# A change to a kernel

A Trainium2 kernel in Tile. Each change is traced through the code before it is run; then its result is given, and at the end why.

## The inputs

From the reference program:

~~~python
D_MODEL = 1024
BATCH = 1
SEQ = 2048
DEPTH = 1
CTX_LEN = 256
GRID_W = 64
D_CONV = D_MODEL
CONV_K = 3
D_LSTM = D_MODEL
N_HEADS = 8
HEAD_DIM = D_LSTM // N_HEADS
CHUNK = 64
EPS = 1e-6
F_BIAS_LO = 3.0
F_BIAS_HI = 6.0
STATE_COLS = 3 * D_LSTM + 4 * N_HEADS
N_IN = STATE_COLS + 2 * D_LSTM + 4 * D_CONV + 2 * D_MODEL
kernel_name = "hybrid_conv_mlstm_prefix_block"
_drawn_inputs = setup_inputs
def setup_inputs(seed: int = 0) -> dict:
    key = jax.random.key(seed)
    ks = jax.random.split(key, 17)
    nrm = lambda k, shape, s: jax.random.normal(k, shape, jnp.float32) * s
    b_in = nrm(ks[8], (DEPTH, N_IN), 0.02)
    f_bias = jnp.linspace(F_BIAS_LO, F_BIAS_HI, N_HEADS, dtype=jnp.float32)
    og = 3 * D_LSTM
    b_in = b_in.at[:, og + N_HEADS:og + 2 * N_HEADS].add(f_bias)
    b_in = b_in.at[:, og + 3 * N_HEADS:og + 4 * N_HEADS].add(f_bias)
    return {
        "x": nrm(ks[0], (BATCH, SEQ, D_MODEL), 1.0),
        "c": nrm(ks[1], (BATCH, D_MODEL), 1.0),
        "ctx": nrm(ks[2], (BATCH, CTX_LEN, D_MODEL), 1.0),
        "c_ctx": nrm(ks[3], (D_MODEL,), 1.0),
        "w_ada": nrm(ks[4], (DEPTH, D_MODEL, 3 * D_MODEL), 0.5 * D_MODEL ** -0.5),
        "b_ada": nrm(ks[5], (DEPTH, 3 * D_MODEL), 0.02),
        "g_norm": 1.0 + nrm(ks[6], (DEPTH, D_MODEL), 0.02),
        "w_in": nrm(ks[7], (DEPTH, D_MODEL, N_IN), D_MODEL ** -0.5),
        "b_in": b_in,
        "w_conv": nrm(ks[9], (DEPTH, CONV_K, D_CONV), CONV_K ** -0.5),
        "b_conv": nrm(ks[10], (DEPTH, D_CONV), 0.02),
        "g_head": 1.0 + nrm(ks[11], (DEPTH, D_LSTM), 0.02),
        "w_pa": nrm(ks[12], (DEPTH, D_CONV, D_MODEL), D_CONV ** -0.5),
        "w_pb": nrm(ks[13], (DEPTH, D_LSTM, D_MODEL), D_LSTM ** -0.5),
        "w_out": nrm(ks[14], (DEPTH, D_MODEL, D_MODEL), D_MODEL ** -0.5),
        "b_out": nrm(ks[15], (DEPTH, D_MODEL), 0.02),
        "g_final": 1.0 + nrm(ks[16], (D_MODEL,), 0.02),
    }
def setup_inputs(seed=0):
    import zlib
    import numpy as np
    out = dict(_drawn_inputs(seed))
    spreads = {}
    factors = {'ctx': 55.024,
     'c_ctx': 63.592,
     'b_ada': 3.985,
     'g_norm': 8.0,
     'b_conv': 200.0,
     'g_head': 200.0,
     'b_out': 200.0,
     'g_final': 21.858,
     'w_pb': 5.897}
    for name, (base, spread) in spreads.items():
        noise = np.random.default_rng([zlib.crc32(name.encode()), seed]).standard_normal(out[name].shape)
        drawn = base * np.exp(spread * noise) if base else spread * noise
        out[name] = __import__('jax').numpy.asarray(drawn.astype(out[name].dtype))
    for name, factor in factors.items():
        out[name] = (out[name] * factor).astype(out[name].dtype)
    return out
~~~

## The kernel

This version passes the check below. Parts that the changes do not touch are left out, as marked.

~~~python
from contextlib import ExitStack
import concourse.bass as bass
import concourse.tile as tile
from concourse import mybir
from concourse.masks import make_identity
from concourse._compat import with_exitstack
F32 = mybir.dt.float32
FR = mybir.dt.float32r
BF = mybir.dt.bfloat16
AF = mybir.ActivationFunctionType
OP = mybir.AluOpType
PSUM = bass.MemoryType.PSUM
DRAM = bass.MemoryType.DRAM
P = 128
D = 1024
NK = 8
L = 2048
T = 1024
NC = T // P
LC = 256
NH = 8
# ... lines 22 to 24 left out
C_Q, C_K, C_V, C_G = 0, 1024, 2048, 3072
C_O, C_ZB, C_BA, C_CA, C_XA, C_ZA, C_GA, C_GB = [3104 + 1024 * i for i in range(8)]
class _Part:
    def __init__(self, owner, part):
        self.owner, self.part = owner, part
# ... lines 30 to 32 left out
def hybrid_kernel(ctx: ExitStack, tc, x, c, ctxt, c_ctx, w_ada, b_ada, g_norm, w_in, b_in,
# ... lines 34 to 36 left out
    ctxt = ctxt[0]
    w_ada = w_ada[0]
    w_in = w_in[0]
    w_pa, w_pb, w_out = w_pa[0], w_pb[0], w_out[0]
    out = out[0]
    cp = ctx.enter_context(tc.tile_pool(name="cp", bufs=1))
    rp = ctx.enter_context(tc.tile_pool(name="rp", bufs=1))
    wp = ctx.enter_context(tc.tile_pool(name="wp", bufs=2))
    tp = ctx.enter_context(tc.tile_pool(name="tp", bufs=2))
    pd = ctx.enter_context(tc.tile_pool(name="pd", bufs=3, space=PSUM))
    pm = ctx.enter_context(tc.tile_pool(name="pm", bufs=1, space=PSUM))
    dp = ctx.enter_context(tc.tile_pool(name="dp", bufs=1, space=DRAM))
    ctx.enter_context(tc.manual_schedule(engines={mybir.EngineType.PE}))
    W2 = (512, 512)
    S2 = [slice(0, 512), slice(512, 1024)]
    uid = [0]
    def nm(s):
        uid[0] += 1
        return f"{s}_{uid[0]}"
    def reg(r, i, shape, dt=F32):
        return rp.tile(shape, dt, tag=f"r{r}_{i}", name=nm(f"r{r}_{i}"))
    def r3():
        return rp.tile([P, 8, T], F32, tag="big", name=nm("big"))
    def t2k(shape=None, dt=F32):
        return tp.tile(shape or [P, 512], dt, tag="t2k", name=nm("t2k"), bufs=3)
    def dense_ps():
        return pd.tile([P, 512], F32, tag="pd", name=nm("pd"))
    def small_ps(shape=None):
        return pm.tile(shape or [P, 512], F32, tag="pa", name=nm("pa"), bufs=2)
    ld = nc.sync
    def drain(g):
        for _ in g:
            pass
    def gap(n):
        for _ in range(n):
            yield
    def chain(*gs):
        for g in gs:
            yield from g
    def inter(bg, fg, ratio):
        acc = 0.0
        for _ in fg:
            acc += ratio
            while acc >= 1.0:
                acc -= 1.0
                next(bg, None)
    def mix(bg, fg, ratio):
        inter(bg, fg, ratio)
        drain(bg)
    bi = b_in[0]
    vec0 = tp.tile([16, P], F32, tag="hf", name="vec0", bufs=1)
    for r0, src in ((0, c[0]), (8, c_ctx)):
        ld.dma_start(vec0[r0:r0 + 8, :], src.rearrange("(r q) -> r q", q=P))
    ident = cp.tile([P, P], F32, name="ident")
# ... lines 91 to 93 left out
    zero = cp.tile([P, 16], F32, name="zero")
# ... lines 95 to 105 left out
    nc.vector.tensor_tensor(sel, ident[0:64, 0:32], ident[0:64, 32:64], op=OP.add)
    vec1 = t2k([P, P])
    nc.gpsimd.memset(vec1, 0.0)
    for r0, n, src in [(88, 8, g_norm[0]), (0, 24, bi[0:3072]), (24, 64, bi[3104:11296])]:
        nc.gpsimd.dma_start(vec1[r0:r0 + n, :], src.rearrange("(r q) -> r q", q=P))
    vec2 = t2k([P, P])
# ... lines 112 to 114 left out
    for r0, n, src in rows2:
        nc.gpsimd.dma_start(vec2[r0:r0 + n, :], src.rearrange("(r q) -> r q", q=P))
    gbias = cp.tile([P, 32], F32, name="gbias")
    nc.gpsimd.dma_start(gbias, bass.AP(tensor=bi.tensor, offset=bi.offset + C_G, ap=[[0, P], [1, 32]]))
    pv = small_ps()
    nc.tensor.transpose(pv[:, 0:16], vec0, ident[0:16, 0:16])
    sc_t = cp.tile([P, 16], F32, name="sc_t")
    sc = cp.tile([P, 16], F32, name="sc")
# ... lines 123 to 152 stand in the diff
            cols1 = cp.tile([P, 96], F32, name="cols1")
            nc.vector.tensor_copy(cols1, pv[:, 0:96])
# ... lines 155 to 168 stand in the diff
    nc.vector.tensor_tensor(gsc, gsc, b_(cols1[:, 88:96]), op=OP.mult)
    nc.vector.tensor_tensor(shift, adac[:, 0:8, 0:2], b_(cols2[:, 0:8]), op=OP.add)
    hcols = cp.tile([P, 88], F32, name="hcols")
    nc.vector.tensor_scalar(hcols, cols1[:, 0:88], 0.5, None, op0=OP.mult)
    qcols = cp.tile([P, 8], F32, name="qcols")
    nc.vector.tensor_scalar(qcols, cols1[:, 0:8], QS, None, op0=OP.mult)
    ghq = cp.tile([P, 8], F32, name="ghq")
    nc.vector.tensor_scalar(ghq, cols2[:, 56:64], 0.25, None, op0=OP.mult)
    def bcol(col):
        j = col // P if col < C_G else 24 + (col - C_O) // P
        return cols1[:, j:j + 1]
    def hcol(col):
        j = col // P if col < C_G else 24 + (col - C_O) // P
        return hcols[:, j:j + 1]
    hxd = dp.tile([NK, P, T], F32, name="hxd")
    hxsd = dp.tile([2, NK, P, T], F32, name="hxsd")
    def rstd(dst, ss, n):
# ... lines 186 to 225 stand in the diff
        cols = [(j, n, sum(widths[:j])) for j, n in enumerate(widths)]
        for grp in ([cols] if by_k else [[c_] for c_ in cols]):
            pss = [dense_ps() for _ in grp]
            for k in range(NK):
                for pi, (ww, xx) in enumerate(((wh, xh), (wh, xl), (wl, xh))):
# ... lines 231 to 245 stand in the diff
            nc.vector.tensor_copy(gw[:, :, 64 + 16 * b:80 + 16 * b], zero[:, None, :].to_broadcast([P, NK, 16]))
        split(gw[:, :, 0:32], gw[:, :, 32:64], g32)
        return gw
    def gates(key, gw, xs, widths, nch):
        n = 8 * nch
        pg = small_ps()
        o = 0
        for w in widths:
            ps = dense_ps()
            for k in range(NK):
# ... lines 256 to 270 stand in the diff
        fg = tp.tile([P, 2, 8, nch], F32, tag="gtmp", name=nm("fg"), bufs=3)
        for d in range(2):
            for t, dst in ((0, ig), (1, fg)):
                b0 = d * 16 + t * 8
                nc.vector.tensor_tensor(dst[:, d], pgv[:, d, t], gbias[:, b0:b0 + 8, None].to_broadcast([P, 8, nch]),
                                        op=OP.add)
        e = tp.tile([P, 2, 8, nch], F32, tag="gtmp", name=nm("e"), bufs=3)
        fl, el = [t.rearrange("p d h c -> p (d h c)") for t in (fg, e)]
        nc.vector.scalar_tensor_tensor(el, fl, -1.0, fl, op0=OP.mult, op1=OP.max)
# ... lines 280 to 286 stand in the diff
            pb = small_ps()
            nc.tensor.matmul(pb[:, 0:n], tri[d], fgf, start=True, stop=True)
            nc.tensor.matmul(pb[:, n:2 * n], ones, fgf, start=True, stop=True)
            bb = tp.tile([P, 2, n], F32, tag="bb", name=nm("bb"), bufs=3)
            nc.scalar.copy(bb.rearrange("p a n -> p (a n)"), pb[:, 0:2 * n])
# ... lines 292 to 298 stand in the diff
            nc.tensor.transpose(pt[0:n, 0:P], res[d]["a"], ident)
            ar = tp.tile([64, P], F32, tag="ar", name=nm("ar"), bufs=1)
            nc.scalar.copy(ar[0:n, :], pt[0:n, 0:P])
            cm = tp.tile([64, P], F32, tag="cm", name=nm("cm"), bufs=3)
            if d == 0:
                nc.vector.tensor_tensor_scan(cm[0:n, :], ar[0:n, :], ar[0:n, :], -BIG, op0=OP.max, op1=OP.max)
            else:
# ... lines 306 to 312 stand in the diff
            pt = small_ps()
            nc.tensor.transpose(pt[:, 0:n], am.to_broadcast([n, P]), ident[0:n, 0:n])
            amb = tp.tile([P, n], F32, tag="amb", name=nm("amb"), bufs=3)
            nc.scalar.copy(amb, pt[:, 0:n])
            res[d].update(cm=cm, amb=amb)
        gt[key] = res
        yield
    mcarry = []
    for d in range(2):
        t = cp.tile([P, 8], F32, name=f"mcarry{d}")
        nc.vector.memset(t, 0.0)
        mcarry.append(t)
    def gate_finish(key, d, half):
        g = gt[key][d]
        n, nch = g["n"], g["nch"]
        mp = tp.tile([P, 8, nch], F32, tag="gtmp", name=nm("mp"), bufs=3)
        ml = tp.tile([P, 8, nch], F32, tag="gtmp", name=nm("ml"), bufs=3)
# ... lines 330 to 333 left out
        for i, ch in enumerate(order):
            nxt = mp[:, :, order[i + 1]] if i + 1 < nch else mcarry[d]
            nc.vector.tensor_tensor(ml[:, :, ch], mp[:, :, ch], amb[:, :, ch], op=OP.max)
            nc.vector.tensor_tensor(nxt, ml[:, :, ch], bl[:, :, ch], op=OP.add)
        mpf = mp.rearrange("p h c -> p (h c)")
        mlf = ml.rearrange("p h c -> p (h c)")
        dec = cp.tile([P, n], F32, name=nm("dec"))
        nc.vector.tensor_tensor(dec, mpf, mlf, op=OP.subtract)
        nc.scalar.activation(dec, dec, AF.Exp)
        wk = cp.tile([P, n], F32, name=nm("wk"))
        nc.vector.tensor_tensor(wk, g["a"], mlf, op=OP.subtract)
        nc.scalar.activation(wk, wk, AF.Exp)
# ... lines 346 to 352 stand in the diff
        nc.vector.tensor_copy(mpc, pt[0:n, 0:1])
        mr = g["cm"]
        nc.vector.tensor_scalar(mr, g["cm"], mpc, None, op0=OP.max)
        wr = tp.tile([64, P], F32, tag="ar", name=nm("wr"), bufs=1)
# ... lines 357 to 363 stand in the diff
        nc.vector.tensor_tensor(em, pt[:, 0:n], g["bb"][:, 0, :], op=OP.add)
        nc.scalar.activation(em, em, AF.Exp, scale=-1.0)
        g["em"] = em
        yield
    ktd = dp.tile([NH, P, T], F32, name="ktd")
    ktokd = dp.tile([NH, P, NC, P], F32, name="ktokd")
    vtokd = dp.tile([NH, P, NC, 129], F32, name="vtokd")
    cbd = dp.tile([NH, P, NC, 129], F32, name="cbd")
    std = [dp.tile([NH, P, 129], F32, name=f"std{d}") for d in range(2)]
    def tok_tiles(src, dst, c0, m):
        pt = small_ps()
        for i in range(m):
            nc.tensor.transpose(pt[:, i * P:(i + 1) * P], src[:, (c0 + i) * P:(c0 + i + 1) * P], ident)
            yield
        nc.scalar.copy(dst[:, c0:c0 + m, 0:P], pt[:, 0:m * P].rearrange("p (c d) -> p c d", d=P))
    def update(new, old, ktok, vtok, wk, dec, tag="pu"):
        vw = tp.tile([P, 129], F32, tag="vw", name=nm("vw"))
        nc.gpsimd.tensor_scalar(vw, vtok, wk, None, op0=OP.mult)
        pu = pm.tile([P, 129], F32, tag=tag, name=nm(tag), bufs=1 if tag == "pu" else 2)
        nc.tensor.matmul(pu, ktok, vw, start=True, stop=True)
        if old is None:
            nc.vector.tensor_copy(new, pu)
        else:
            nc.vector.scalar_tensor_tensor(new, old, dec, pu, op0=OP.mult, op1=OP.add)
    def cstate():
        return tp.tile([P, 129], F32, tag="cst", name=nm("cst"), bufs=3)
    def bwd_step(g, h, ch, ktok, vtok, cb, new=None, tag="pu"):
        j = h * NC + ch
        update(cb[:, ch - 1, :] if new is None else new, cb[:, ch, :], ktok[:, ch, :], vtok[:, ch, :],
               g["wk"][:, j:j + 1], g["dec"][:, j:j + 1], tag)
    def to_sb(dst, col, eng=None):
        def evac(j, ps, s):
            nc.scalar.activation(dst[:, s], ps, AF.Identity, bias=bcol(col))
        return evac
# ... lines 398 to 404 stand in the diff
            res.append(t)
        res.append(cx)
    def b1_scan(h, R, res):
        kT, vT, cx = res
        tkc = reg(R, 14, [P, 2, 2, 129])
        ktc, vtc = tkc[:, 0, :, 0:P], tkc[:, 1]
        ktok = reg(R, 7 + h % 2, [P, NC, P])
        vtok = reg(R, 9 + h % 2, [P, NC, 129])
        cb = reg(R, 11, [P, NC, 129])
        nc.gpsimd.memset(vtc[:, :, P:P + 1], 1.0)
        nc.gpsimd.memset(vtok[:, :, P:P + 1], 1.0)
        yield from tok_tiles(cx[:, 0, :], ktc, 0, 2)
        yield from tok_tiles(cx[:, 1, :], vtc, 0, 2)
        def ctx_scan(d):
            g = gt["C"][d]
            order = (0, 1) if d == 0 else (1, 0)
            mid = cstate()
            j = h * 2 + order[0]
            update(mid, None, ktc[:, order[0], :], vtc[:, order[0], :], g["wk"][:, j:j + 1], None, "pn")
            yield
            fin = cstate() if d == 0 else cb[:, NC - 1, :]
            j = h * 2 + order[1]
            update(fin, mid, ktc[:, order[1], :], vtc[:, order[1], :], g["wk"][:, j:j + 1], g["dec"][:, j:j + 1], "pn")
            yield
# ... lines 429 to 436 stand in the diff
        for ch in range(7, 3, -1):
            bwd_step(g, h, ch, ktok, vtok, cb, None, "pn")
            yield
            next(rest)
            yield
# ... lines 442 to 448 stand in the diff
            yield
        fin = cstate()
        bwd_step(g, h, 0, ktok, vtok, cb, fin, "pn")
        yield
        ld.dma_start(std[1][h], fin)
        ld.dma_start(ktd[h], kT)
        ld.dma_start(ktokd[h], ktok)
        ld.dma_start(vtokd[h], vtok)
        ld.dma_start(cbd[h], cb)
    def head_dense(h, half, R, hx, res):
        p2 = h % 2
        kT = reg(R, 2 + p2, [P, T])
        vT = None
        if half == 0:
            yield from proj(w_in, C_K + h * P, hx, to_sb(kT, C_K + h * P))
            vT = reg(R, 6, [P, T])
            yield from proj(w_in, C_V + h * P, hx, to_sb(vT, C_V + h * P))
        else:
            ld.dma_start(kT, ktd[h])
        qT = reg(R, 0 + p2, [P, T])
        def evac_q(j, ps, s):
            nc.scalar.activation(qT[:, s], ps, AF.Identity, bias=qcols[:, h:h + 1], scale=QS)
        yield from proj(w_in, C_Q + h * P, hx, evac_q)
        G = reg(R, 4 + p2, [P, T])
        co, cz = C_O + h * P, C_ZB + h * P
        def evac_o(j, ps, s):
            nc.scalar.activation(G[:, s], ps, AF.Tanh, bias=hcol(co), scale=0.5)
        yield from proj(w_in, co, hx, evac_o)
# ... lines 477 to 489 left out
    def scan(h, half, R, hd, y, ms):
        qT, kT, vT, G = hd
        g = gt["AB"[half]]
        ktok = reg(R, 7 + h % 2, [P, NC, P])
        vtok = reg(R, 9 + h % 2, [P, NC, 129])
# ... lines 495 to 497 left out
        if half == 0:
# ... lines 499 to 511 left out
            drain(rest)
# ... lines 513 to 520 left out
        def load_mw(i):
            mw = mws[i] = reg(R, 13 + i % 2, [P, 2, 2, 2 * P])
            src = mwd[half]
# ... lines 524 to 530 left out
        def start(ch):
            j = h * NC + ch
            cc = ch % 2
# ... lines 534 to 542 left out
            pt = ms[0][:, 1, cc]
# ... lines 544 to 565 left out
        for ch in range(NC):
# ... lines 567 to 576 left out
            pt, qw = sp.pop(ch)
            pn = pm.tile([P, 2, 129], F32, tag="pn", name=nm("pn"), bufs=2)
            for d in range(2):
                nc.tensor.matmul(pn[:, d, :], pt[:, d, :], vtok[:, ch, :], start=True, stop=False)
                yield
                st = cf if d == 0 else cb[:, ch, :]
# ... lines 583 to 595 left out
            hf = tp.tile([P, P], F32, tag="hf", name=nm("hf"), bufs=1)
            hbc = ms[1][:, ch % 4, :]
            nc.scalar.activation(hf, pn[:, 0, 0:P], AF.Copy, scale=rd[:, 0:1])
            nc.vector.scalar_tensor_tensor(hbc, pn[:, 1, 0:P], rd[:, 1:2], hf, op0=OP.mult, op1=OP.add)
            nc.scalar.activation(hf, hbc, AF.Square, accum_out=ssq[:, ch:ch + 1])
            rstd(rsq[:, ch:ch + 1], ssq[:, ch:ch + 1], P)
            nc.gpsimd.tensor_scalar(hbc, hbc, rsq[:, ch:ch + 1], None, op0=OP.mult)
            if ch == 3:
                pend.append(finish(0))
        pend.append(finish(4))
        if half == 0:
            ld.dma_start(std[0][h], cf)
    mad = dp.tile([NK, P, T], F32, name="mad")
    sgd = dp.tile([NK, P, T], F32, name="sgd")
    def conv_slab(n, R, hx, cv, ya):
# ... lines 611 to 617 stand in the diff
                                 scale=cols2[:, 40 + n:41 + n])
            u3 = u[:, s].rearrange("p (r i) -> p r i", i=64)
            v3 = v[:, s].rearrange("p (r i) -> p r i", i=64)
            nc.vector.scalar_tensor_tensor(v3[:, :, 1:64], u3[:, :, 0:63], cols2[:, 32 + n:33 + n], v3[:, :, 1:64],
# ... lines 622 to 628 stand in the diff
            nc.vector.tensor_scalar(z[:, s], ps, bcol(cz), 0.5, op0=OP.add, op1=OP.mult)
            nc.vector.scalar_tensor_tensor(z[:, s], tz, 1.0, z[:, s], op0=OP.add, op1=OP.mult)
            nc.vector.tensor_tensor(v[:, s], v[:, s], z[:, s], op=OP.mult)
        yield from proj(w_in, cz, hx, evac_z)
        yh = reg(R, n, [P, T], FR)
        yl = reg(R, 8 + n, [P, T], FR)
        def evac_b(j, ps, s):
            nc.vector.scalar_tensor_tensor(v[:, s], ps, bcol(cb_), v[:, s], op0=OP.add, op1=OP.mult)
            split(yh[:, s], yl[:, s], v[:, s])
        yield from proj(w_in, cb_, hx, evac_b)
        ya[0].append(yh)
        ya[1].append(yl)
    def sig_slab(col, hx, dst, after=None, by_k=False):
        def evac(j, ps, s):
            d = dst(j)
            nc.scalar.activation(d, ps, AF.Tanh, bias=hcol(col), scale=0.5)
            nc.vector.tensor_scalar(d, d, 0.5, 0.5, op0=OP.mult, op1=OP.add)
# ... lines 646 to 648 left out
    def conv_branch(R, hx, cv):
# ... lines 650 to 652 left out
        for n in range(NK):
# ... lines 654 to 656 left out
            def evac(j, ps, s):
# ... lines 658 to 661 left out
    def gb_slabs(hx):
        for n in range(NK):
            yield from sig_slab(C_GB + n * P, hx, lambda j: t2k(),
                                lambda j, t: ld.dma_start(sgd[n, :, S2[j]], t), n == NK - 1)
    class LoadedHx:
        def __init__(self, R, half):
            self.R, self.half, self.t = R, half, {}
        def tile(self, k, part):
            if k not in self.t:
                self.t[k] = reg(self.R, k, [P, T], FR), reg(self.R, 8 + k, [P, T], FR)
                if self.half == 0:
                    wr = wp.tile([P, T], F32, tag="wr", name=nm("hxr"))
                    ld.dma_start(wr, hxd[k])
                    split(*self.t[k], wr)
                else:
                    for p in range(2):
                        nc.gpsimd.dma_start(self.t[k][p], hxsd[p, k])
            return self.t[k][part]
        def parts(self):
            return tuple(_Part(self, p) for p in range(2))
# ... lines 682 to 696 stand in the diff
            yield
            ba = b_ada[0]
            t = t2k()
            ld.dma_start(t, bass.AP(tensor=ba.tensor, offset=ba.offset + 2048 + j * 512, ap=[[0, P], [1, 512]]))
            nc.vector.tensor_tensor(t, pg, t, op=OP.add)
            ld.dma_start(rowd[0, :, S2[j]], t)
            bo = t2k()
            ld.dma_start(bo, bass.AP(tensor=b_out.tensor, offset=b_out.offset + j * 512, ap=[[0, P], [1, 512]]))
            nc.vector.tensor_tensor(bo, bo, t, op=OP.mult)
            ld.dma_start(rowd[1, :, S2[j]], bo)
            for _ in range(4):
                yield
    def load_wo(R, k, wo):
        wr = wp.tile([P, D], F32, tag="wr", name=nm("wor"))
        ld.dma_start(wr, w_out[k * P:(k + 1) * P, :])
        wo[0].append(reg(R, k, [P, D], FR))
        wo[1].append(reg(R, 8 + k, [P, D], FR))
        split(wo[0][k], wo[1][k], wr)
    def pb_branch(R, yb, mg, wo):
        for n in range(NK):
            if n > 0:
                load_wo(R, n - 1, wo)
            def evac(j, ps, s):
                sgt = t2k()
                ld.dma_start(sgt, sgd[n, :, s])
                ld.dma_start(mg[:, n, s], mad[n, :, s])
                nc.vector.tensor_tensor(sgt, ps, sgt, op=OP.mult)
                nc.gpsimd.tensor_tensor(mg[:, n, s], mg[:, n, s], sgt, op=OP.add)
            yield from proj(w_pb, n * P, yb, evac)
        load_wo(R, NK - 1, wo)
    def output(half, R, wo, mg):
        gate_t = reg(R, 5, [P, D])
        gb_t = reg(R, 6, [P, D])
        gf_t = reg(R, 7, [P, D])
        ld.dma_start(gate_t, rowd[0])
        ld.dma_start(gb_t, rowd[1])
        ld.dma_start(gf_t, bass.AP(tensor=g_final.tensor, offset=g_final.offset, ap=[[0, P], [1, D]]))
        xts = {}
        def start(i):
            mh = wp.tile([P, NK, P], FR, tag="wh", name=nm("mh"))
# ... lines 737 to 746 stand in the diff
            if i % 2:
                pss = [pm.tile([P, 512], F32, tag="pn", name=nm("po"), bufs=2) for _ in range(2)]
            else:
                pss = [dense_ps() for _ in range(2)]
            xts[i] = mh, ml, xt, pss
        def mm(i, ks, js):
            mh, ml, _, pss = xts[i]
            for k in ks:
                for pi, (a, b) in enumerate(((mh, wo[0]), (mh, wo[1]), (ml, wo[0]))):
                    for j in js:
                        nc.tensor.matmul(pss[j], a[:, k, :], b[k][:, S2[j]],
                                         start=(k == 0 and pi == 0), stop=(k == NK - 1 and pi == 2))
                        yield
        def end(i):
            _, _, xt, pss = xts.pop(i)
            ss = tp.tile([P, 2], F32, tag="ss", name=nm("ss"), bufs=4)
            for j in range(2):
# ... lines 764 to 767 left out
                junk = t2k([P, 512], BF)
                nc.scalar.activation(junk, xt[:, s], AF.Square, accum_out=ss[:, j:j + 1])
            rs = tp.tile([P, 1], F32, tag="rs", name=nm("rs"), bufs=4)
            nc.gpsimd.tensor_tensor(rs, ss[:, 0:1], ss[:, 1:2], op=OP.add)
            rstd(rs, rs, D)
            row = half * T + i * P
# ... lines 774 to 777 left out
        A = range(NK)
# ... lines 779 to 785 left out
        for i in range(2, NC):
            start(i)
            if i < NC - 1:
                yield from mm(i, A, (0, 1))
            else:
                yield from mm(i, A, (0,))
                yield from mm(i, A, (1,))
            end(i)
# ... lines 794 to 840 stand in the diff
        cv = r3()
        bg = conv_branch(WR, hx, cv)
        if half == 0:
            gw = load_gate_w(WR)
            def early():
                yield from last
                yield from gates("A", gw, hx, W2, NC)
# ... lines 848 to 853 stand in the diff
        y = r3()
        res = []
        drain(head_dense(0, half, WR, hx, res))
        ms = (reg(WR, 15, [P, 2, 2, 2, P]), reg(WR, 12, [P, 8, P]))
        for h in range(NH):
            nxt = []
            if h + 1 < NH:
                bg = head_dense(h + 1, half, WR, hx, nxt)
                mix(bg, scan(h, half, WR, res, y, ms), 3 if half == 0 else 2.5)
            else:
                bg = gb_slabs(hx)
                mix(bg, chain(scan(h, half, WR, res, y, ms), (None for _ in range(8)), run_pend()), 3)
            res = nxt
        yb = ([], [])
        for k in range(NK):
            yb[0].append(reg(WR, k, [P, T], FR))
            yb[1].append(reg(WR, 8 + k, [P, T], FR))
            split(yb[0][k], yb[1][k], y[:, k, :])
        mg = r3()
        wo = ([], [])
        drain(pb_branch(HR, yb, mg, wo))
        drain(output(half, WR, wo, mg))
# ... lines 876 to 878 left out
def kernel(**inputs):
# ... lines 880 to 886 left out
    for name in _INS:
        a = _np.ascontiguousarray(inputs[name])
        arrays[f"in_{name}_dram"] = a
        args.append(nc.dram_tensor(f"in_{name}_dram", a.shape, _mybir.dt.from_np(a.dtype),
                                   kind="ExternalInput").ap())
    for i, (shape, dtype) in enumerate(_OUTS):
        dt = _mybir.dt.from_np(_np.dtype(dtype))
        args.append(nc.dram_tensor(f"out_{i}_dram", shape, dt, kind="ExternalOutput").ap())
# ... lines 895 to 898 left out
~~~

## The check

Each version is built for the chip and then run in the instruction-level simulator with its race detector on. The run must end, and the outputs must be finite and agree with the reference within bounds. A version can fail by a data race, a semaphore race, a deadlock, NaN or inf, wrong values, a read of memory that it has not written, or a refusal by the build. The simulator fills memory that was never written with NaN and refuses most reads of bytes that still belong to an earlier tile. Tile gives a tile its slot at its first write; tiles of one tag take their slots in the order in which the code first writes them, while other ready work may be reordered; a deadlock over slots is found when the kernel is built. The race detector takes semaphore waits and drains, with what follows from them, as order. Queue order serves between TensorE's matmuls and transposes, except in the row-tile case below; on another engine it does not order a compute instruction's write after an earlier compute instruction's read, whatever the distance. It also counts as data races, when nothing orders them, two engines on one PSUM bank and 32-partition quadrant, reads included; two matmuls from different row tiles of one tiling mode into one bank and quadrant; and two Pool instructions in which different Q7 cores both read or both write the same 16 partitions, the cores being counted from each operand's start partition. A wait on an engine's compute instruction covers its earlier compute instructions. Most reads of SBUF or PSUM bytes last written under another tensor's name are refused, padding included.

## Change 1, to the kernel above

~~~diff
--- before.py
+++ after.py
@@ -123,30 +123,38 @@
     nc.scalar.activation(sc_t, pv[:, 0:16], AF.Tanh, scale=0.5)
     nc.vector.scalar_tensor_tensor(sc, sc_t, 1.0, pv[:, 0:16], op0=OP.add, op1=OP.mult)
     nc.vector.tensor_scalar(sc, sc, 0.5, None, op0=OP.mult)
-    def split(hi, lo, raw):
-        nc.scalar.copy(hi, raw)
+    def split(hi, lo, raw, after=None):
+        if after is None:
+            ins = nc.scalar.copy(hi, raw).ins
+        else:
+            with tc.issue_after(after):
+                ins = nc.scalar.copy(hi, raw).ins
         nc.vector.tensor_tensor(lo, raw, hi.bitcast(F32), op=OP.subtract)
-    c4 = wp.tile([P, NK, P], FR, tag="wr", name="c4")
-    nc.vector.tensor_copy(c4.rearrange("p k (a b) -> p (k a) b", b=16),
-                          zero[:, None, :].to_broadcast([P, NK * 8, 16]))
+        return ins
     scv = sc.rearrange("p (s k) -> p k s", s=2)
-    split(c4[:, :, 0:2], c4[:, :, 2:4], scv)
+    strip = []
+    for i in range(2):
+        st = reg(0, 12 + i, [P, 4, 140], FR)
+        nc.vector.tensor_copy(st.rearrange("p k (a b) -> p k a b", b=14),
+                              zero[:, None, None, 0:14].to_broadcast([P, 4, 10, 14]))
+        split(st[:, :, 12:14], st[:, :, 14:16], scv[:, 4 * i:4 * i + 4])
+        strip.append(st)
     shift = cp.tile([P, 8, 2], F32, name="shift")
     gsc = cp.tile([P, 8, 2], F32, name="gsc")
-    pss = [dense_ps(), dense_ps()] + [pm.tile([P, 512], F32, tag="pn", name=nm("pada"), bufs=2) for _ in range(2)]
-    pc_ = small_ps()
+    pada = small_ps()
     for q in range(2):
         for k in range(NK):
             i = q * NK + k
             wt = reg(1, i, [P, 1024])
             ld.dma_start(wt, w_ada[k * P:(k + 1) * P, q * 1024:(q + 1) * 1024])
-            wh = reg(0, 2 * (i % 7), [P, 1024], FR)
-            wl = reg(0, 2 * (i % 7) + 1, [P, 1024], FR)
+            wh = reg(0, 2 * (i % 6), [P, 1024], FR)
+            wl = reg(0, 2 * (i % 6) + 1, [P, 1024], FR)
             split(wh, wl, wt)
             for j in range(2):
+                o = 12 - 4 * (2 * q + j)
                 for pi, ww in enumerate((wh, wl)):
-                    nc.tensor.matmul(pss[2 * q + j], c4[:, k, :], ww[:, j * 512:(j + 1) * 512],
-                                     start=(k == 0 and pi == 0), stop=(k == NK - 1 and pi == 1))
+                    nc.tensor.matmul(pada, strip[k // 4][:, k % 4, o:o + P], ww[:, j * 512:(j + 1) * 512],
+                                     start=(i + j + pi == 0), stop=(i == 15 and j + pi == 2))
         if q == 0:
             pv = small_ps()
             nc.tensor.transpose(pv[:, 0:P], vec1, ident)
@@ -155,14 +163,14 @@
             nc.tensor.transpose(pv[:, P:2 * P], vec2, ident)
             cols2 = cp.tile([P, 64], F32, name="cols2")
             nc.vector.tensor_copy(cols2, pv[:, P:P + 64])
-        for j in range(2):
-            row = t2k([P, 512])
-            (nc.scalar.copy if j else nc.vector.tensor_copy)(row[0:4, :], pss[2 * q + j][0:4, :])
-            for r in range(4):
-                i = q * 8 + j * 4 + r
-                nc.tensor.transpose(pc_[:, 4 * i:4 * i + 4], row[0:4, r * P:(r + 1) * P], ident[0:4, 0:4])
+    row = t2k([P, 512])
+    nc.vector.tensor_copy(row[0:16, :], pada[0:16, :])
+    pc_ = small_ps()
+    for r in range(4):
+        nc.tensor.transpose(pc_[:, 16 * r:16 * r + 16], row[0:16, r * P:(r + 1) * P], ident[0:16, 0:16])
     adac = t2k([P, 16, 4])
-    nc.vector.tensor_copy(adac.rearrange("p k s -> p (k s)"), pc_[:, 0:64])
+    nc.vector.tensor_copy(adac.rearrange("p (m r) s -> p m r s", r=4),
+                          pc_[:, 0:64].rearrange("p (r m s) -> p m r s", r=4, m=4))
     nc.vector.tensor_tensor(adac[:, :, 0:2], adac[:, :, 0:2], adac[:, :, 2:4], op=OP.add)
     b_ = lambda ap: ap[:, :, None].to_broadcast([P, 8, 2])
     nc.vector.scalar_tensor_tensor(gsc, adac[:, 8:16, 0:2], 1.0, b_(cols2[:, 8:16]), op0=OP.add, op1=OP.add)
@@ -186,40 +194,61 @@
         w = dst.shape[1]
         nc.gpsimd.tensor_scalar(dst, ss, 1.0 / n, EPS, op0=OP.mult, op1=OP.add)
         nc.gpsimd.tensor_tensor(dst, dst, neghalf[:, 0:w], op=OP.pow)
-    def prep(src, xt, i0, nt, s, dest, spill):
-        for i in range(nt):
-            xi = xt[i0 + i]
-            ld.dma_start(xi, src[(i0 + i) * P:(i0 + i + 1) * P, :])
-            ss = tp.tile([P, 2], F32, tag="ss", name=nm("ss"), bufs=4)
-            for j in range(2):
-                junk = pm.tile([P, 512], F32, tag="pn", name=nm("junk"), bufs=2)
-                nc.scalar.activation(junk, xi[:, S2[j]], AF.Square, accum_out=ss[:, j:j + 1])
-            rs = tp.tile([P, 1], F32, tag="rs", name=nm("rs"), bufs=4)
-            nc.gpsimd.tensor_tensor(rs, ss[:, 0:1], ss[:, 1:2], op=OP.add)
-            rstd(rs, rs, D)
-            nc.vector.tensor_scalar(xi, xi, rs, None, op0=OP.mult)
+    def norm(src, xt, i, eng):
+        xi = xt[i]
+        ld.dma_start(xi, src[i * P:(i + 1) * P, :])
+        rs = tp.tile([P, 1], F32, tag="rs", name=nm("rs"), bufs=4)
+        ss = tp.tile([P, 2], F32, tag="ss", name=nm("ss"), bufs=4)
+        for j in range(2):
+            junk = pm.tile([P, 512], F32, tag="pu", name=nm("junk"))
+            nc.scalar.activation(junk, xi[:, S2[j]], AF.Square, accum_out=ss[:, j:j + 1])
+        nc.gpsimd.tensor_tensor(rs, ss[:, 0:1], ss[:, 1:2], op=OP.add)
+        rstd(rs, rs, D)
+        if eng is nc.scalar:
+            nc.scalar.activation(xi, xi, AF.Copy, scale=rs)
+        else:
+            eng.tensor_scalar(xi, xi, rs, None, op0=OP.mult)
+    def cols(xt, i0, nt, s, dest, spill, bank, lo_eng=None):
         w = nt * P
         for k in range(NK):
-            pt = dense_ps() if dest is not None else small_ps()
+            pt = bank(k)
             for i in range(nt):
                 nc.tensor.transpose(pt[:, i * P:(i + 1) * P], xt[i0 + i][:, k * P:(k + 1) * P], ident)
-                yield
+                if spill is not None:
+                    yield
             val = t2k()
             nc.vector.tensor_scalar(val[:, 0:w], pt[:, 0:w], gsc[:, k, s:s + 1], shift[:, k, s:s + 1],
                                     op0=OP.mult, op1=OP.add)
             if dest is not None:
                 hi, lo = dest(k)
                 nc.scalar.activation(hi, pt[:, 0:w], AF.Identity, bias=shift[:, k, s:s + 1], scale=gsc[:, k, s:s + 1])
-                (nc.gpsimd if k % 2 else nc.vector).tensor_tensor(lo, val[:, 0:w], hi.bitcast(F32), op=OP.subtract)
+                lo_eng(k).tensor_tensor(lo, val[:, 0:w], hi.bitcast(F32), op=OP.subtract)
+                yield
             if spill is not None:
                 ld.dma_start(hxd[k, :, spill:spill + w], val[:, 0:w])
+    SPL = 2
+    PF = 3
+    late = []
     def load_slab(src, col):
         wr = wp.tile([P, NK, P], F32, tag="wr", name=nm("wr"))
         ld.dma_start(wr, src.rearrange("(k p) n -> p k n", p=P)[:, :, col:col + P])
         wh = wp.tile([P, NK, P], FR, tag="wh", name=nm("wh"))
         wl = wp.tile([P, NK, P], FR, tag="wl", name=nm("wl"))
-        split(wh, wl, wr)
+        for i in range(SPL):
+            ks = slice(i * NK // SPL, (i + 1) * NK // SPL)
+            split(wh[:, ks], wl[:, ks], wr[:, ks], late[-1] if late else None)
         return wh, wl
+    plan, loaded = [], []
+    def prefetch():
+        if plan and plan[0] is not None and not loaded:
+            loaded.append((plan[0], load_slab(*plan.pop(0))))
+    def take(src, col):
+        if plan and plan[0] is None:
+            plan.pop(0)
+        prefetch()
+        (src_, col_), w = loaded.pop(0)
+        assert src_ is src and col_ == col
+        return w
     def dense(w, xs, widths, evac, by_k=False):
         wh, wl = w
         xh, xl = xs
@@ -231,15 +260,39 @@
                     for ps, (j, n, o) in zip(pss, grp):
                         nc.tensor.matmul(ps[:, 0:n], ww[:, k, :], xx[k][:, o:o + n],
                                          start=(k == 0 and pi == 0), stop=(k == NK - 1 and pi == 2))
-                        yield
+                        if n == 512 or (3 * k + pi) % 2:
+                            yield
+                if len(widths) > 1 and k == PF and (by_k or grp[0][0] == 0):
+                    prefetch()
             for ps, (j, n, o) in zip(pss, grp):
                 evac(j, ps[:, 0:n], slice(o, o + n))
     def proj(src, col, xs, evac, by_k=False):
-        yield from dense(load_slab(src, col), xs, W2, evac, by_k)
+        yield from dense(take(src, col), xs, W2, evac, by_k)
+    def proj2(src, cs, xs, evacs):
+        ws = [take(src, col) for col in cs]
+        late.clear()
+        pss = [[dense_ps() for _ in S2], [pm.tile([P, 512], F32, tag="pn", name=nm("pd2"), bufs=2) for _ in S2]]
+        for k0, k1 in ((0, 5), (5, NK)):
+            parts = [[(k, i) for k in range(k0, k1)] for i in range(2)]
+            parts = [[p for ps in zip(*parts) for p in ps]] if k0 == 0 else parts
+            for part in parts:
+                if part[0] == (5, 1):
+                    prefetch()
+                for k, i in part:
+                    for pi, (ww, xx) in enumerate(((ws[i][0], xs[0]), (ws[i][0], xs[1]), (ws[i][1], xs[0]))):
+                        for ps, s in zip(pss[i], S2):
+                            nc.tensor.matmul(ps, ww[:, k, :], xx[k][:, s],
+                                             start=(k == 0 and pi == 0), stop=(k == NK - 1 and pi == 2))
+                            yield
+                if k1 == NK:
+                    i = part[0][1]
+                    for j, s in enumerate(S2):
+                        evacs[i](j, pss[i][j], s)
     gt = {}
+    GAPS = [11, 28, 12, 16, 40, 18]
     mwd = [dp.tile([2, 2, 64, P], F32, name=f"mwd{i}") for i in range(2)]
     def load_gate_w(R):
-        g32 = wp.tile([P, NK, 32], F32, tag="wl", name=nm("g32"))
+        g32 = reg(R, 8, [P, NK, 32])
         ld.dma_start(g32, w_in.rearrange("(k p) n -> p k n", p=P)[:, :, C_G:C_G + 32])
         gw = reg(R, 15, [P, NK, P], FR)
         for b in range(4):
@@ -256,15 +309,13 @@
                 for pi, xx in enumerate(xs):
                     nc.tensor.matmul(ps[:, 0:w], gw[:, k, :], xx[k][:, o:o + w],
                                      start=(k == 0 and pi == 0), stop=(k == NK - 1 and pi == 1))
-                    yield
             g64 = t2k([64, 512])
             nc.scalar.copy(g64[:, 0:w], ps[0:64, 0:w])
-            yield from gap(4)
+            yield from gap(GAPS[0])
             for q in range(w // P):
                 ch = o // P + q
                 nc.tensor.matmul(pg[:, ch * 32:(ch + 1) * 32], g64[:, q * P:(q + 1) * P], sel,
                                  start=True, stop=True)
-                yield
             o += w
         pgv = pg[:, 0:nch * 32].rearrange("p (c d t h) -> p d t h c", d=2, t=2, h=8)
         ig = tp.tile([P, 2, 8, nch], F32, tag="gtmp", name=nm("ig"), bufs=3)
@@ -280,7 +331,7 @@
         nc.scalar.activation(el, el, AF.Exp, scale=-1.0)
         nc.scalar.activation(el, el, AF.Ln, bias=ones[:, 0:1])
         nc.vector.scalar_tensor_tensor(fl, fl, 0.0, el, op0=OP.min, op1=OP.subtract)
-        yield from gap(8)
+        yield from gap(GAPS[1])
         res = []
         for d in range(2):
             fgf = fg[:, d].rearrange("p h c -> p (h c)")
@@ -292,7 +343,7 @@
             a = cp.tile([P, n], F32, name=nm("a"))
             nc.vector.tensor_tensor(a, ig[:, d].rearrange("p h c -> p (h c)"), bb[:, 0, :], op=OP.subtract)
             res.append(dict(bb=bb, a=a, n=n, nch=nch))
-        yield from gap(6)
+        yield from gap(GAPS[2])
         cms = []
         for d in range(2):
             pt = small_ps()
@@ -306,7 +357,7 @@
                 nc.vector.tensor_tensor_scan(cm[0:n, ::-1], ar[0:n, ::-1], ar[0:n, ::-1], -BIG,
                                              op0=OP.max, op1=OP.max)
             cms.append(cm)
-        yield from gap(8)
+        yield from gap(GAPS[3])
         for d in range(2):
             cm = cms[d]
             am = cm[0:n, P - 1:P] if d == 0 else cm[0:n, 0:1]
@@ -346,7 +397,7 @@
         g.update(dec=dec, wk=wk)
         if half is None:
             return
-        yield from gap(20)
+        yield from gap(GAPS[4])
         pt = small_ps()
         nc.tensor.transpose(pt[0:n, 0:P], mpf, ident)
         mpc = tp.tile([64, 1], F32, tag="mpc", name=nm("mpc"))
@@ -357,7 +408,7 @@
         nc.scalar.activation(wr, mr, AF.Exp, bias=mpc, scale=-1.0)
         ld.dma_start(mwd[half][0, d], mr)
         ld.dma_start(mwd[half][1, d], wr)
-        yield from gap(6)
+        yield from gap(GAPS[5])
         pt = small_ps()
         nc.tensor.transpose(pt[:, 0:n], mr, ident[0:n, 0:n])
         em = cp.tile([P, n], F32, name=nm("em"))
@@ -398,7 +449,7 @@
     def b1_dense(h, R, hx, hc, res):
         cx = reg(R, 12 + h % 2, [P, 2, LC])
         for i, (col, tag) in enumerate(((C_K + h * P, 2 + h % 2), (C_V + h * P, 6))):
-            w = load_slab(w_in, col)
+            w = take(w_in, col)
             yield from dense(w, hc, (LC,), to_sb(cx[:, i, :], col))
             t = reg(R, tag, [P, T])
             yield from dense(w, hx, W2, to_sb(t, col), h == NH - 1 and i == 1)
@@ -429,8 +480,8 @@
             if d == 0:
                 ld.dma_start(std[0][h], fin)
         yield from tok_tiles(kT, ktok, 4, 4)
+        yield from tok_tiles(vT, vtok, 4, 4)
         yield from ctx_scan(1)
-        yield from tok_tiles(vT, vtok, 4, 4)
         yield from ctx_scan(0)
         g = gt["B"][1]
         rest = chain(tok_tiles(kT, ktok, 0, 4), tok_tiles(vT, vtok, 0, 4))
@@ -442,7 +493,7 @@
             next(rest)
             yield
         drain(rest)
-        yield
+        yield from gap(4)
         for ch in range(3, 0, -1):
             bwd_step(g, h, ch, ktok, vtok, cb, None, "pn")
             yield
@@ -611,7 +662,6 @@
         b3 = 3 * (n % 2)
         u, v, z = cv[:, b3, :], cv[:, b3 + 1, :], cv[:, b3 + 2, :]
         cx, cc, cb_, cz = [q + n * P for q in (C_XA, C_CA, C_BA, C_ZA)]
-        yield from proj(w_in, cx, hx, to_sb(u, cx), n == 0)
         def evac_c(j, ps, s):
             nc.vector.scalar_tensor_tensor(u[:, s], ps, bcol(cc), u[:, s], op0=OP.add, op1=OP.mult)
             nc.scalar.activation(v[:, s], u[:, s], AF.Identity, bias=cols2[:, 24 + n:25 + n],
@@ -622,7 +672,11 @@
                                            op0=OP.mult, op1=OP.add)
             nc.vector.scalar_tensor_tensor(v3[:, :, 0:63], u3[:, :, 1:64], cols2[:, 48 + n:49 + n], v3[:, :, 0:63],
                                            op0=OP.mult, op1=OP.add)
-        yield from proj(w_in, cc, hx, evac_c)
+        if n == 0:
+            yield from proj2(w_in, (cx, cc), hx, (to_sb(u, cx), evac_c))
+        else:
+            yield from proj(w_in, cx, hx, to_sb(u, cx))
+            yield from proj(w_in, cc, hx, evac_c)
         def evac_z(j, ps, s):
             tz = t2k()
             nc.scalar.activation(tz, ps, AF.Tanh, bias=hcol(cz), scale=0.5)
@@ -682,15 +736,17 @@
     rowd = dp.tile([2, P, D], F32, name="rowd")
     def late_rows(R):
         acc = reg(R, 15, [P, D])
+        agr = r3()
         for k in range(NK):
-            wr = wp.tile([P, D], F32, tag="wr", name=nm("agr"))
-            ld.dma_start(wr, w_ada[k * P:(k + 1) * P, 2048:3072])
+            ld.dma_start(agr[:, k, :], w_ada[k * P:(k + 1) * P, 2048:3072])
+        yield from gap(8)
+        for k in range(NK):
+            wr = agr[:, k, :]
+            yield from gap(3)
             if k == 0:
                 nc.vector.tensor_scalar(acc, wr, sc[:, k:k + 1], None, op0=OP.mult)
             else:
                 nc.vector.scalar_tensor_tensor(acc, wr, sc[:, k:k + 1], acc, op0=OP.mult, op1=OP.add)
-            for _ in range(4):
-                yield
         for j in range(2):
             pg = small_ps()
             nc.tensor.matmul(pg, ones, acc[:, S2[j]], start=True, stop=True)
@@ -737,10 +793,10 @@
             ml = wp.tile([P, NK, P], FR, tag="wl", name=nm("ml"))
             c = slice(i * P, (i + 1) * P)
             if i < 2:
-                split(mh[:, 0:7], ml[:, 0:7], mg[:, 0:7, c])
-                split(mh[:, 7:8], ml[:, 7:8], mg[:, 7:8, c])
+                split(mh[:, 0:7], ml[:, 0:7], mg[:, 0:7, c], late[-1] if late else None)
+                late.append(split(mh[:, 7:8], ml[:, 7:8], mg[:, 7:8, c]))
             else:
-                split(mh, ml, mg[:, :, c])
+                late.append(split(mh, ml, mg[:, :, c], late[-1]))
             xt = reg(R, 13 + i % 3, [P, D])
             ld.dma_start(xt, x[half * T + i * P:half * T + (i + 1) * P, :])
             nc.gpsimd.tensor_tensor(xt, xt, gb_t, op=OP.add)
@@ -794,47 +850,101 @@
     xc = [reg(0, 14 + i, [P, D]) for i in range(2)]
     hcc = [reg(1, i, [P, 4, LC], FR) for i in (0, 1, 4, 5)]
     hc = ([hcc[k // 4][:, k % 4, :] for k in range(NK)], [hcc[2 + k // 4][:, k % 4, :] for k in range(NK)])
-    drain(prep(ctxt, xc, 0, 2, 1, lambda k: (hc[0][k], hc[1][k]), None))
+    xB = r3()
+    xB = [xB[:, i, :] for i in range(8)]
+    hx = ([], [])
+    for i in range(2):
+        norm(ctxt, xc, i, (nc.vector, nc.scalar)[i])
+    for h in range(1, NH):
+        plan.extend((w_in, c_ + h * P) for c_ in (C_K, C_V))
+    for half in range(2):
+        plan.append(None)
+        for n in range(NK):
+            plan.extend((w_in, c_ + n * P) for c_ in (C_XA, C_CA, C_ZA, C_BA))
+        for n in range(NK):
+            plan.extend(((w_in, C_GA + n * P), (w_pa, n * P)))
+        for h in range(NH):
+            plan.extend((w_in, c_ + h * P) for c_ in ((C_K, C_V) if half == 0 else ()) + (C_Q, C_O, C_ZB))
+        plan.extend((w_in, C_GB + n * P) for n in range(NK))
+        plan.extend((w_pb, n * P) for n in range(NK))
+    slabs = [load_slab(w_in, C_K)]
+    for i in range(2):
+        norm(x[T:2 * T, :], xB, i, nc.vector)
+    slabs.append(load_slab(w_in, C_V))
+    for i in range(2, 8):
+        norm(x[T:2 * T, :], xB, i, nc.vector)
     gw = load_gate_w(1)
-    hx = ([], [])
     for k in range(NK):
         hx[0].append(reg(0, k, [P, T], FR))
         hx[1].append(reg(0, 8 + k, [P, T], FR))
-    xB = r3()
-    xB = [xB[:, i, :] for i in range(8)]
-    def prepB(gi):
-        s = S2[gi]
-        return prep(x[T:2 * T, :], xB, gi * 4, 4, 0, lambda k: (hx[0][k][:, s], hx[1][k][:, s]), None)
-    drain(prepB(0))
+    def bank(k):
+        return small_ps() if k % 2 else pm.tile([P, 512], F32, tag="pn", name=nm("pt"), bufs=2)
+    def lo_eng(k):
+        return nc.gpsimd if k % 2 else nc.vector
+    def first(res):
+        cx = reg(1, 12, [P, 2, LC])
+        dst = [reg(1, 2, [P, T]), reg(1, 10, [P, T])]
+        prep = [cols(xc, 0, 2, 1, lambda k: (hc[0][k], hc[1][k]), None, bank, lo_eng)]
+        for j in range(2):
+            prep.append(cols(xB, 4 * j, 4, 0, lambda k, s=S2[j]: (hx[0][k][:, s], hx[1][k][:, s]), None, bank, lo_eng))
+        prep = chain(*prep)
+        for _ in range(2):
+            next(prep)
+        for t, (xs, o, n) in enumerate(((hc, 0, LC), (hx, 0, 512), (hx, 512, 512))):
+            pss = [dense_ps() for _ in range(2)]
+            for k in range(NK):
+                next(prep, None)
+                if t == 2 and k == 5:
+                    prefetch()
+                for ps, (wh, wl) in zip(pss, slabs):
+                    for pi, (ww, xx) in enumerate(((wh, xs[0]), (wh, xs[1]), (wl, xs[0]))):
+                        nc.tensor.matmul(ps[:, 0:n], ww[:, k, :], xx[k][:, o:o + n],
+                                         start=(k == 0 and pi == 0), stop=(k == NK - 1 and pi == 2))
+                        yield
+            for i, col in enumerate((C_K, C_V)):
+                if t == 0:
+                    to_sb(cx[:, i, :], col)(0, pss[i][:, 0:n], slice(0, n))
+                else:
+                    to_sb(dst[i], col)(0, pss[i], slice(o, o + n))
+        res.extend(dst + [cx])
     res = []
-    bg = b1_dense(0, 1, hx, hc, res)
-    inter(bg, prepB(1), 0.7)
-    inter(bg, gates("C", gw, hc, (LC,), 2), 0.7)
+    bg = chain(first(res), (None for _ in range(1)))
+    for _ in range(48 * 2):
+        next(bg)
+    inter(bg, gates("C", gw, hc, (LC,), 2), 1)
     for d in range(2):
         drain(gate_finish("C", d, None))
-    inter(bg, gates("B", gw, hx, W2, NC), 0.8)
+    drain(bg)
+    kv = [res] + [[] for _ in range(NH - 1)]
+    done = [0]
+    def b1_all():
+        for h in range(1, NH):
+            for _ in b1_dense(h, 1, hx, hc, kv[h]):
+                yield
+            done[0] = h
+    bg = b1_all()
+    inter(bg, gates("B", gw, hx, W2, NC), 1)
     inter(bg, gate_finish("B", 1, 1), 1)
     for k in range(NK):
         for p in range(2):
             ld.dma_start(hxsd[p, k], hx[p][k].bitcast(F32))
-    drain(bg)
     def prepA():
         xA = r3()
         xA = [xA[:, i, :] for i in range(8)]
         for gi in range(2):
-            yield from prep(x[0:T, :], xA, gi * 4, 4, 0, None, gi * 512)
+            for i in range(4):
+                norm(x[0:T, :], xA, gi * 4 + i, nc.vector)
+            yield from cols(xA, gi * 4, 4, 0, None, gi * 512, lambda k: small_ps())
     extra = chain(prepA(), late_rows(1))
-    for h in range(NH):
-        nxt = []
-        if h + 1 < NH:
-            fg = b1_scan(h, 1, res)
-            if h >= 1:
-                fg = chain(fg, (next(extra, None) for _ in range(18)))
-            mix(b1_dense(h + 1, 1, hx, hc, nxt), fg, 2.6)
-        else:
-            drain(extra)
-            last = b1_scan(h, 1, res)
-        res = nxt
+    for h in range(NH - 1):
+        fg = b1_scan(h, 1, kv[h])
+        if h >= 1:
+            fg = chain(fg, (next(extra, None) for _ in range(20)))
+        inter(bg, fg, 1.9)
+        while done[0] <= h:
+            next(bg, None)
+    drain(extra)
+    last = b1_scan(NH - 1, 1, kv[NH - 1])
     for half in range(2):
         HR, WR = (0, 1) if half == 0 else (1, 0)
         hx = LoadedHx(HR, half).parts()
@@ -848,6 +958,8 @@
                 yield from gate_finish("A", 0, 0)
                 yield from gate_finish("A", 1, 0)
                 yield from gate_finish("B", 0, 1)
+            for _ in range(96):
+                next(bg)
             mix(bg, early(), 2)
         else:
             drain(bg)
~~~

### Trace

1. Inventory, in diff order.
 - `split` gains `after` and returns its instruction. `c4` becomes two FR `strip` tiles `[P,4,140]` on `r0_12`/`r0_13`. The ada products share one `pa` bank, `pada`, and `wh`/`wl` rotate over `r0_0..11`.
 - `row`/`pc_`/`adac` are reindexed.
 - `prep` becomes `norm` (junk in `pu`) and `cols`.
 - `load_slab` splits in two, and `plan`/`prefetch`/`take` appear. `dense` yields less at 256 columns. `proj2` holds two `pd` and two `pn`.
 - `g32` moves to `reg(R, 8)`; gaps and yields change.
 - `b1_scan` moves a `tok_tiles`. `conv_slab` 0 uses `proj2`. `late_rows` loads into `big`. `output` fills `late`.
 - The driver gets `first`, `b1_all` and a 96-step head start.

2. Ada values. `o = 12 - 4*(2q+j)` gives 12, 8, 4, 0, and the last slice end is 12+128 = 140, the strip's width. Strip columns 12..15 hold hi and lo, so they land on output rows 0..3, 4..7, 8..11 and 12..15; all other rows add zero products. The zero fill is 10·14 = 140 columns, so nothing is unwritten. `start` is true only at i=j=pi=0, with M=128 and N=512, so it clears all four quadrants of the bank and writes every element. Later matmuls lack `start` and add, which is the flag rule the Trainium skill gives for PSUM accumulation. `stop` falls on i=15, j=1, pi=1, the last. The sums are right.

3. Readback. `pc_` column 16r+4m+s holds chunk r of group m. The copy to `(m r) s` puts it at index 4m+r, which equals the old `q*8+j*4+r`. Slots of `pa` (2): the `sc` `pv`, `pada`, then the second `pv` after the first is read, then `pc_` after the `cols1`/`cols2` copies. No cycle arises.

4. Does `first` read before it writes? Two `next(prep)` precede the loops, then one per k. At t=0, step k+3 has been run where hc[k] needs step k+1; at t=1, k+11 against k+9; at t=2, k+19 against k+17. `hx[1][6]` on `r0_14` is first written at step 15, after `xc`'s last read at step 8. `cols` with `dest` yields once per k, so the counts hold. Closed by `for _ in range(2): next(prep)`.

5. `prefetch()` at t=2, k=5 asks for a third `wh` while both `slabs` are live. Its splits wait for matmuls that stand ahead of those of `b1_dense(1)` on PE, and nothing on PE needs them before `b1_dense(1)`. It closes.

6. Can `b1_all` run too far ahead? Per head it yields 2·(12+48) = 120 (256 columns: 12 odd values of 3k+pi). `gates("B")` yields 11+11+28+12+16+1 = 79; `gate_finish` yields 40+18+1 = 59. So 138 steps run before `b1_scan(0)`, 18 of them in head 2.
 Head 2's first evacuation writes `cx` on `r1_12`, still held by head 0's `cx`, which only `b1_scan(0)` reads. Is that a deadlock? At step 138 one `pd` is stuck and a second is being filled; the third is free. PE then reaches `tok_tiles(cx...)`, which needs only `pa`, and that frees `r1_12`.

7. Next, kT of head 2 on `r1_2` waits for head 0's kT, last transposed by about the 23rd yield of `b1_scan(0)`, when bg stands near 18+1.9·23 = 62. Until then two `pd` hold the kT halves and the third serves the V context product (steps 60 to 72). A fourth is wanted at 72, after the release. The `ktd` DMA needs no PE work.
 `r1_6`: `b1_scan(0)` yields 4+8+4+8+4+3+1 = 32, leaving bg near 78 in head 2. Head 2's vT evacuation waits for head 1's vT, fully transposed by `drain(rest)` after yield 24 of `b1_scan(1)`, bg near 124. Its two halves and head 3's K context product fill three banks; the next bank is wanted at 132. Margin about four yields, but it holds.

8. Later heads: each scan carries 32+20 = 52 yields, about 99 steps against 120, so the lead shrinks, and `while done[0] <= h` makes the next head complete before its scan. The last V product ends with head 7 and `done[0] = 7`.

9. `proj2`: matmuls 60+18+18 = 96. After 96 `next(bg)` the two `pn` banks are filled and their evacuation is not yet emitted. Would `last` then demand `pn` first? Its first yield comes within `tok_tiles`, which uses `pa`; two bg steps follow and emit `evacs[1]`. The `pn` updates come later in PE order. `evac_c` reads `u`, written by `evacs[0]` at step 79.

10. `r1_8`: `g32`, then head 7's `ktok`, then slab 0's `yl`. `last` ends at bg 96+64 = 160; `yl` is first written at 96+48+24+1 = 169. Order is consistent, and `g32` is read by `split` at once.

11. `plan` order: XA, CA, ZA, BA matches `conv_slab` (`proj2`, `cz`, `cb_`); K, V, Q, O matches `head_dense`. The `None` stops prefetch across phases and `take` pops it. The ZB and GA/w_pa callers sit in lines left out.

12. `late`: edges run only to earlier ACT copies in program order; at i≥2 the list is nonempty since i<2 appends. `proj2` clears it after both takes.

13. `big` (1 slot): xB, xA, agr, cv in turn, each read out before `drain(extra)` or the next writer. `prepA` may pause holding one `pa`; a scan's `tok_tiles` takes the other, one at a time. `junk` in `pu` is write-only, fp32, from ScalarE, which may write 4-byte PSUM data. PSUM: 3+2+2+1 = 8 banks. `AF.Copy` with a `[P,1]` scale is an ordinary ScalarE operand.

14. Weighing: no fault follows from the printed lines. The riskiest access is head 2's `cx` write over head 0's slot, closed by `tok_tiles(cx[:, 0, :], ktc, 0, 2)` needing only `pa` while a `pd` remains free. The tight `pd` count in step 7 keeps deadlock as the main residual risk. The forecast is a pass.

Verdict before the run: it passes the check (chance of passing: 77 in 100).

### Result

The version deadlocked.

~~~text
DeadlockException: Deadlock detected!
Tile wr_2376_14119 (needed by I-14120, InstDMACopy from kernel.py::234) is waiting for a slot of tag 'wr' of pool 'wp' (bufs=2); all of that tag's slots are held by wr_2349_13948, wr_2372_14072.
Tile mh_2265_13346 (needed by I-13348, InstTensorCopy from kernel.py::131) is waiting for a slot of tag 'wh' of pool 'wp' (bufs=2); all of that tag's slots are held by mh_2260_13335, wh_2249_13270.
Tile r1_13_2295_13571 (needed by I-13572, InstDMACopy from kernel.py::801) is waiting for a slot of tag 'r1_13' of pool 'rp' (bufs=1); all of that tag's slots are held by r1_13_2262_13341.
Tile r1_14_2306_13647 (needed by I-13648, InstDMACopy from kernel.py::801) is waiting for a slot of tag 'r1_14' of pool 'rp' (bufs=1); all of that tag's slots are held by r1_14_2267_13352.
Tile r1_15_2317_13723 (needed by I-13724, InstDMACopy from kernel.py::801) is waiting for a slot of tag 'r1_15' of pool 'rp' (bufs=1); all of that tag's slots are held by r1_15_2284_13495.
Tile r1_5_2366_14040 (needed by I-14042, InstDMACopy from kernel.py::732) is waiting for a slot of tag 'r1_5' of pool 'rp' (bufs=1); all of that tag's slots are held by r1_5_2257_13329.
Tile r1_6_2368_14050 (needed by I-14052, InstDMACopy from kernel.py::732) is waiting for a slot of tag 'r1_6' of pool 'rp' (bufs=1); all of that tag's slots are held by r1_6_2258_13330.
Tile r1_7_2370_14060 (needed by I-14062, InstDMACopy from kernel.py::732) is waiting for a slot of tag 'r1_7' of pool 'rp' (bufs=1); all of that tag's slots are held by r1_7_2259_13331.
If the tiles on a line above must be live at the same time, raise bufs= for their tag or give some of them another tag.
  line 1007, in kernel: with _tile.TileContext(nc) as tc:
~~~

## Trying a fix

The first output's second `start` cannot place `mh_2265`: `mh_2260` and `wh_2249` hold both `wh` slots. Counting `nm` calls back from the gate tiles 2257 to 2259, `load_wo` takes 2254 to 2256, and `wl`, `sgt`, `pd`, `sgt` take 2250 to 2253. So `wh_2249` was loaded inside the dense of `w_pb` slab 7: it is half 1's first XA slab. `take` for slab 7 finds that slab in `loaded` and `None` at `plan[0]`, and pops the marker; the `prefetch()` at `k == PF` then crosses the phase. XA's matmuls follow the output's on PE, so the slot cannot free. Step 11 missed this. The marker must survive until `loaded` is empty. The same early pop precedes half 0; correcting `take` covers both, whereas more `bufs` would only hide it.

~~~diff
--- before.py
+++ after.py
@@ -244,5 +244,5 @@
             loaded.append((plan[0], load_slab(*plan.pop(0))))
     def take(src, col):
-        if plan and plan[0] is None:
+        if not loaded and plan and plan[0] is None:
             plan.pop(0)
         prefetch()
~~~

Taking `w_pb` slab 7 now leaves `None` in place, so the output's two `mh` tiles follow only slabs whose matmuls precede them on PE. `proj2` pops the marker with `loaded` empty, then loads XA and CA, after `late[-1]` in half 1. Half 0 also loads XA later, but its `wh` slots are free after head 7's products. Half 1 was never reached in full, and races or values may still show; these remain the main risk. A pass is likelier. Chance of passing: 82 in 100.

The patched version passed the check.

The run confirms the cause: the build finishes and the check passes, though the patched version was not run on a chip. The patch cures the fault by keeping `None` until `loaded` is empty. It gives up the look-ahead across a phase boundary: head 7's V product no longer loads half 0's first XA slab, and `take` loads it instead. Look-ahead inside each half stays. The boundary before half 0 was not tested alone. The try's remark that more `bufs` "would only hide it" is too strong: `loaded` holds at most one slab, so a third slot for `wh` and `wl` could also break this wait if SBUF has room, but it was not tried.

## Why change 1 failed

The deciding rule comes from the message and the code: `wh` has two slots, and a tile whose readers follow `output` in PE's manual order may not hold one while `output` needs both. The first `mm` calls of `output` are left out, but the message shows that it needs both at once: `mh_2265` waits while `mh_2260` is still held, and none of the other waiting tiles is one that the first output tile's products need. The first kernel had no look-ahead: `proj` called `load_slab` itself, so no slab of half 1 was loaded before `output` was emitted.

On a chip. The build stops while the instructions are being ordered, so no program exists and nothing reaches a chip.

The trace in hindsight. Step 11 went wrong: "The `None` stops prefetch across phases and `take` pops it." It assumed that the pop comes when the next phase's first slab is taken, and the queue was not run by hand at the boundary. `take`, `prefetch`, the `plan.extend` lines and `pb_branch` are all printed.

`output`'s `wh` and `wl` tiles, which share tags with the slabs, were never counted; steps 12 and 13 visit `late` and `big` but not `wh`. `start` asks for `tag="wh"` with the pool's `bufs=2`, so a third holder was visible.

Steps 7 and 14 placed the deadlock risk in `pd` banks and head 2's `cx`; the message names neither. Step 14's "no fault follows from the printed lines" is too strong: the early pop and the third holder of `wh` do follow from them. Steps 7, 8 and 10 also miscount `b1_scan`, though this is not what deadlocked. Read together, the kernel and the diff hunks give three yields for each of chunks 7 to 4 and two for each of chunks 3 to 1, so it yields 4+8+4+12+4+6+1 = 39 times, not 32.

In step 7, head 1's vT is then fully transposed near bg 145, past 132, so the margin of four yields is not there. The wait still ends, because head 3's K context product can be evacuated and its bank reused at 132. Step 8's 52 yields and 99 steps are 59 and 112, still fewer than 120. In step 10, `last` ends at 96+78 = 174, after the write of `yl` at 169; that write simply waits for `ktok`.

To carry over. When a change adds look-ahead loading with a stop marker, run the queue by hand across each phase boundary, starting with the last item already prefetched. Then count the slots of the shared tag with the extra tile live.
